# A change to a kernel

A Trainium2 kernel in Tile for eight cores. Each change is traced through the code before it is run; then its result is given, and at the end why.

## The inputs

From the reference program:

~~~python
D_MODEL = 1024
BATCH = 1
SEQ = 256
DEPTH = 2
N_MIXERS = 2
N_HEADS = 16
HEAD_DIM = D_MODEL // N_HEADS
MOBA_BLOCK = 256
MOBA_TOPK = 3
Q_CHUNK = 64
CONV_WIDTH = 31
D_FF = 2816
N_SUB = 3
N_ATTN = (DEPTH + 1) // 2
N_CONV = DEPTH // 2
EPS = 1e-6
kernel_name = "moba_conformer_conv_hybrid_adaln"
_drawn_inputs = setup_float32
def setup_float32(seed: int = 0) -> dict:
    key = jax.random.key(0)
    ks = jax.random.split(key, 24)
    D = D_MODEL
    nrm = lambda k, shape, fan_in: jax.random.normal(k, shape, jnp.float32) * (fan_in ** -0.5)
    small = lambda k, shape, s: jax.random.normal(k, shape, jnp.float32) * s
    return {
        "x": jax.random.normal(ks[0], (BATCH, SEQ, D), jnp.float32),
        "c": jax.random.normal(ks[1], (BATCH, D), jnp.float32),
        "norm_g": 1.0 + small(ks[2], (DEPTH, N_SUB, D), 0.02),
        "ada_w": nrm(ks[3], (DEPTH, D, N_SUB * 3 * D), D),
        "ada_b": small(ks[4], (DEPTH, N_SUB * 3 * D), 0.02),
        "ffn_w_in": nrm(ks[5], (DEPTH, 2, D, 2 * D_FF), D),
        "ffn_w_out": nrm(ks[6], (DEPTH, 2, D_FF, D), D_FF),
        "attn_w_qkv": nrm(ks[7], (N_ATTN, D, 3 * N_HEADS * HEAD_DIM), D),
        "attn_g_q": 1.0 + small(ks[8], (N_ATTN, HEAD_DIM), 0.02),
        "attn_g_k": 1.0 + small(ks[9], (N_ATTN, HEAD_DIM), 0.02),
        "attn_w_o": nrm(ks[10], (N_ATTN, N_HEADS * HEAD_DIM, D), N_HEADS * HEAD_DIM),
        "conv_w_pw1": nrm(ks[11], (N_CONV, D, 2 * D), D),
        "conv_b_pw1": small(ks[12], (N_CONV, 2 * D), 0.02),
        "conv_w_dw": nrm(ks[13], (N_CONV, CONV_WIDTH, D), CONV_WIDTH),
        "conv_b_dw": small(ks[14], (N_CONV, D), 0.02),
        "conv_ln_g": 1.0 + small(ks[15], (N_CONV, D), 0.02),
        "conv_ln_b": small(ks[16], (N_CONV, D), 0.02),
        "conv_w_pw2": nrm(ks[17], (N_CONV, D, D), D),
        "conv_b_pw2": small(ks[18], (N_CONV, D), 0.02),
    }
def setup_float32(seed=0):
    import zlib
    import numpy as np
    out = dict(_drawn_inputs(seed))
    spreads = {}
    factors = {'norm_g': 3.196,
     'attn_g_q': 8.0,
     'attn_g_k': 8.0,
     'conv_b_pw1': 8.0,
     'conv_b_dw': 6.927,
     'conv_ln_g': 8.0,
     'conv_ln_b': 8.0,
     'conv_b_pw2': 5.934}
    for name, (base, spread) in spreads.items():
        noise = np.random.default_rng([zlib.crc32(name.encode()), seed]).standard_normal(out[name].shape)
        drawn = base * np.exp(spread * noise) if base else spread * noise
        out[name] = __import__('jax').numpy.asarray(drawn.astype(out[name].dtype))
    for name, factor in factors.items():
        out[name] = (out[name] * factor).astype(out[name].dtype)
    return out
def setup_inputs():
    return {k: jnp.asarray(v).astype(jnp.bfloat16) for k, v in setup_float32(0).items()}
~~~

## The kernel

This version passes the check below. Lines that stand in the diff are not repeated here, as marked.

~~~python
import numpy as np
import concourse.bass as bass
from concourse import mybir
BF = mybir.dt.bfloat16
HF = mybir.dt.float16
F32 = mybir.dt.float32
I32 = mybir.dt.int32
ALU = mybir.AluOpType
ACT = mybir.ActivationFunctionType
AX = mybir.AxisListType
# ... lines 11 to 18 stand in the diff
        "c": (None, ALL),
        "ada_w": (None, ALL, None),
        "ffn_w_out": (None, None, ALL, None),
        "attn_w_o": (None, ALL, None),
        "conv_w_pw2": (None, ALL, None),
        "conv_w_dw": (None, None, ALL),
        "conv_b_dw": (None, ALL),
    }
# ... lines 27 to 43 stand in the diff
    k = np.arange(256)[None, :]
    d = (k - 128 - q).astype(np.float32)
    d[d > 0] = -1e30
    slopes = np.array([2.0 ** (-8.0 * (h + 1) / 16) for h in range(16)], np.float32)
    sl = np.repeat(slopes.reshape(8, 1, 2), 128, axis=1).reshape(1024, 2)
    return d, np.ascontiguousarray(sl)
def kernel(tc, ins, outs):
    nc = tc.nc
    V, S, P, T = nc.vector, nc.scalar, nc.gpsimd, nc.tensor
    out = outs[0]
    dist_np, slope_np = alibi_tables()
    dist_d = nc.inline_tensor(dist_np, name="alibi_dist")
    slope_d = nc.inline_tensor(slope_np, name="alibi_slope")
    from contextlib import ExitStack
    with ExitStack() as st:
        W = st.enter_context(tc.sbuf_pool(name="wts", bufs=1))
        X = st.enter_context(tc.sbuf_pool(name="xch", bufs=1))
# ... lines 61 to 88 stand in the diff
            nc.sync.dma_start(out=x_raw[16 * h:16 * h + 16, :], in_=ins["x"][0, bass.ds(pid * 16 + 128 * h, 16), :])
        for i, nm in enumerate(("attn_g_q", "attn_g_k")):
            nc.sync.dma_start(out=st1[120 + i:121 + i, :].rearrange("o (u d) -> o u d", u=2),
                              in_=ins[nm][:, None, :].broadcast_to([1, 2, 64]))
        nc.sync.dma_start(out=st1[122:123, :], in_=ins["conv_b_dw"][:, :])
# ... lines 94 to 121 stand in the diff
        P.affine_select(out=ident[:], in_=ident[:], compare_op=ALU.not_equal, fill=1.0, base=0,
# ... lines 123 to 151 stand in the diff
        load_ada(3)
        load_wi(2)
        load_wo(2)
        load_ada(4)
        wp1 = W.tile([128, 8, 2, 128], BF, name="wp1")
# ... lines 157 to 200 stand in the diff
        identf = W.tile([128, 128], F32, name="identf")
        bg2 = W.tile([128, 1], F32, name="bg2")
        gqk = W.tile([128, 2], F32, name="gqk")
        bias = W.tile([128, 2, 256], F32, name="bias")
        diag = W.tile([128, 31, 128], HF, name="diag")
        ub = W.tile([128, 288], HF, name="ub")
        gb = W.tile([128, 8], F32, name="gb")
        def params1():
            p = ps_s()
            T.matmul(p[:, 0:125], st1[0:125, :], ident[0:125, 0:125], start=True, stop=True)
            S.copy(pst1[:, 0:125], p[:, 0:125])
            V.tensor_scalar(pst1[:, 72:120], pst1[:, 72:120], RS_C, None, ALU.mult)
        def params2():
            p = ps_s()
            T.matmul(p[:, 0:127], st2[0:127, :], ident[0:127, 0:127], start=True, stop=True)
            S.copy(pst2[:, 0:127], p[:, 0:127])
            V.tensor_scalar(pst2[:, 72:80], pst2[:, 72:80], RS_C, None, ALU.mult)
            V.tensor_scalar(pst2[:, 96:127], pst2[:, 96:127], 0.5, None, ALU.mult)
        def attn_prep():
            for hh in range(2):
                V.tensor_scalar(bias[:, hh, :], dist[:], slope[:, hh:hh + 1], -1.0, ALU.mult, ALU.mult)
            V.tensor_scalar(gqk[:, 0:1], pst1[:, 120:121], -0.125 * RS_C, None, ALU.mult)
            V.tensor_scalar(gqk[:, 1:2], pst1[:, 121:122], RS_C, None, ALU.mult)
        dn = [0]
        def mk_diag(n):
# ... lines 226 to 239 stand in the diff
                gt = W.tile([128, 8], F32, name=f"gt{j}")
                V.tensor_scalar(gt[:], m[:, 16:24], 0.5, None, ALU.mult)
                gate[j] = gt[:]
            if j == 4:
                V.tensor_tensor(gb[:], m[:, 16:24], pst2[:, 88:96], ALU.mult)
        def bc(a):
# ... lines 246 to 259 stand in the diff
            V.tensor_scalar(y[:].bitcast(I32), v.bitcast(I32), -0.5, RS_MAGIC, ALU.mult, ALU.add)
            V.tensor_tensor(a[:], y[:], y[:], ALU.mult)
            V.tensor_tensor(a[:], a[:], v, ALU.mult)
# ... lines 263 to 277 stand in the diff
            return xg
# ... lines 279 to 340 stand in the diff
        def attn(j, h):
            p = ps_up()
            sq = K.tile([128, 256], HF, name="qsq")
            for m in (1, 0):
# ... lines 345 to 351 stand in the diff
            vT = K.tile([128, 128], HF, name="vT")
            S.copy(vT[:], pvt[:, 0:128])
            pm = ps_s()
            T.matmul(pm[:], oner[:], epsr[:], start=True, stop=False)
            T.matmul(pm[:], hblk[:], sq[:], start=False, stop=True)
            pv = ps_s()
            T.matmul(pv[:, 0:128], vT[:], ident[:], start=True, stop=True)
            S.copy(vS[h][:], pv[:, 0:128])
            r = rsqrt(pm[:], [128, 256], "r4")
# ... lines 361 to 367 stand in the diff
            pe = K.tile([128, 2, 128 * nk], HF, name=f"pe{h}", bufs=1)
            sm = K.tile([128, 2], F32, name="sm")
            rs = K.tile([128, 2], F32, name="rs2")
            dg = K.tile([128, 2, 128], HF, name="dg")
            pcs = [ps_up(), ps_up()]
            for hh in range(2):
                for kb in range(nk):
                    T.matmul(pcs[hh][:, 128 * kb:128 * kb + 128], qT[64 * hh:64 * hh + 64, :], kT[kb][64 * hh:64 * hh + 64, :],
                             start=True, stop=True)
                V.tensor_tensor_reduce(sc[:, hh, :], pcs[hh][:, 0:128 * nk], bias[:, hh, 256 - 128 * nk:256], 1.0, 3e38,
                                       ALU.add, ALU.min, mn[:, hh:hh + 1])
                S.activation(pe[:, hh, :], sc[:, hh, :], ACT.Exp, scale=-1.0, bias=mn[:, hh:hh + 1], accum_out=sm[:, hh:hh + 1])
# ... lines 380 to 386 stand in the diff
                for kb in range(nk):
# ... lines 388 to 394 stand in the diff
                    T.matmul(po[64 * hh:64 * hh + 64, 0:128], vS[kb][:, 64 * hh:64 * hh + 64], pts[:, hh * nk + kb, :],
# ... lines 396 to 402 stand in the diff
            th = K.tile([128, 128], F32, name="cth")
            for m in (1, 0):
                for kt in range(8):
# ... lines 406 to 423 stand in the diff
            ps = ps_s()
            for r in range(8):
                T.matmul(ps[:, 0:16], ones[:], u[:, r, :], start=(r == 0), stop=(r == 7))
            mean = K.tile([128, 16], F32, name="mean")
            V.tensor_scalar(mean[:], ps[:, 0:16], 1.0 / 1024, None, ALU.mult)
            z = K.tile([128, 8, 16], F32, name="z")
            V.tensor_tensor(z[:], u[:], mean[:, None, :].broadcast_to([128, 8, 16]), ALU.subtract)
            m2 = K.tile([128, 16], F32, name="m2")
            V.tensor_tensor(m2[:], mean[:], mean[:], ALU.mult)
            pq = ps_s()
            for r in range(8):
                T.matmul(pq[:, 0:16], ones[:], sq[:, r, :], start=(r == 0), stop=(r == 7))
            var = K.tile([128, 16], F32, name="var")
            V.scalar_tensor_tensor(var[:], pq[:, 0:16], EPS, m2[:], ALU.add, ALU.subtract)
            V.tensor_tensor(z[:], z[:], bc(pst2[:, 72:80]), ALU.mult)
            r = rsqrt(var[:], [128, 16], "rs")
            V.tensor_tensor(z[:], z[:], r[:, None, :].broadcast_to([128, 8, 16]), ALU.mult)
            V.tensor_tensor(z[:], z[:], bc(pst2[:, 80:88]), ALU.add)
            tz = K.tile([128, 8, 16], F32, name="zth")
            S.activation(tz[:], z[:], ACT.Tanh, scale=0.5)
# ... lines 444 to 473 stand in the diff
                    yield from attn(j, h)
                elif j == 4:
                    yield from conv(j, h)
                else:
                    yield from ffn(j, (0, 0, 1, 2, 2, 3)[j], h)
                if j < 5:
                    yield from resid(j, h)
            yield from emit_out(h)
# ... lines 482 to 509 stand in the diff
~~~

## The check

Each version is built for the chip and then run in the instruction-level simulator with its race detector on. The run must end, and the outputs must be finite and agree with the reference within bounds. A version can fail by a data race, a semaphore race, a deadlock, NaN or inf, wrong values, a read of memory that it has not written, or a refusal by the build. The simulator fills memory that was never written with NaN and refuses most reads of bytes that still belong to an earlier tile. Tile gives a tile its slot at its first write; tiles of one tag take their slots in the order in which the code first writes them, while other ready work may be reordered; a deadlock over slots is found when the kernel is built. The race detector takes semaphore waits and drains, with what follows from them, as order. Queue order serves between TensorE's matmuls and transposes, except in the row-tile case below; on another engine it does not order a compute instruction's write after an earlier compute instruction's read, whatever the distance. It also counts as data races, when nothing orders them, two engines on one PSUM bank and 32-partition quadrant, reads included; two matmuls from different row tiles of one tiling mode into one bank and quadrant; and two Pool instructions in which different Q7 cores both read or both write the same 16 partitions, the cores being counted from each operand's start partition. A wait on an engine's compute instruction covers its earlier compute instructions. Most reads of SBUF or PSUM bytes last written under another tensor's name are refused, padding included.

## Change 1, to the kernel above

~~~diff
--- before.py
+++ after.py
@@ -11,8 +11,10 @@
 G = [list(range(8))]
 ALL = ("core_a", "core_b", "hbm")
 EPS = 1e-6
+EPS_HI, EPS_LO = 9.9837779998779296875e-07, 1e-6 - 9.9837779998779296875e-07
 RS_MAGIC, RS_M, RS_N, RS_C = float(0x5F3759DF), -3.334442, 4.997493, 0.37550926
 DEPTH = 3
+SLICE = 1.8
 MOD_GAP = (0, 8.0, 8.0, 8.0, 8.0, 8.0)
 def input_shard_spec():
     return {
@@ -27,17 +29,18 @@
 def merge(chains):
     ready = [t for t, _ in chains]
     gens = [g for _, g in chains]
+    urgent = [True] * len(gens)
     live = set(range(len(gens)))
-    free = 0.0
+    free, cur = 0.0, 0
     while live:
-        i = min(live, key=lambda k: (ready[k], k))
-        t = max(ready[i], free)
+        t = max(free, min(ready[k] for k in live))
+        i = min((k for k in live if ready[k] <= t), key=lambda k: (not urgent[k], k != cur, k))
         try:
-            pe, lat = gens[i].send(None)
+            pe, lat, urgent[i] = gens[i].send(None)
         except StopIteration:
             live.discard(i)
             continue
-        free = t + pe
+        free, cur = t + pe, i
         ready[i] = free + lat
 def alibi_tables():
     q = np.arange(128)[:, None]
@@ -61,28 +64,45 @@
         K = st.enter_context(tc.sbuf_pool(name="wrk", bufs=2))
         PS = st.enter_context(tc.psum_pool(name="ps", bufs=1))
         def ps_up():
-            return PS.tile([128, 512], F32, tag="up", bufs=4, name="ps_up")
+            return PS.tile([128, 512], F32, tag="up", bufs=3, name="ps_up")
         def ps_y():
-            return PS.tile([128, 512], F32, tag="y", bufs=2, name="ps_y")
+            return PS.tile([128, 256], F32, tag="y", bufs=3, name="ps_y")
         def ps_s():
             return PS.tile([128, 256], F32, tag="s", bufs=2, name="ps_s")
         c_raw = W.tile([128, 1], BF, name="c_raw")
         nc.scalar.dma_start(out=c_raw[:], in_=ins["c"][0, :].rearrange("(p o) -> p o", o=1))
         st1 = W.tile([128, 128], BF, name="st1")
         st2 = W.tile([128, 128], BF, name="st2")
-        nc.sync.dma_start(out=st1[0:72, :], in_=ins["ada_b"][0, :].rearrange("(r p) -> r p", p=128))
-        nc.sync.dma_start(out=st1[72:120, :], in_=ins["norm_g"].rearrange("l s (r p) -> (l s r) p", p=128))
         ada = []
+        bulk_q = []
+        chain = []
+        def bulk(out_, in_, us):
+            bulk_q.append((out_, in_, us))
+        def dep(d, on, why):
+            tc.add_manual_dep(d.ins, on.ins.name, mybir.DependencyInfo(
+                mybir.DependencyClass.Sync, mybir.DependencyReason.DATA), reason=why)
+        def bulk_go(us, after=None):
+            while bulk_q and us > 0:
+                out_, in_, t = bulk_q.pop(0)
+                us -= t
+                d = nc.sync.dma_start(out=out_, in_=in_)
+                if after is not None:
+                    dep(d, after, "behind the send")
+                elif len(chain) >= DEPTH:
+                    dep(d, chain[-DEPTH], "pace")
+                chain.append(d)
         def load_ada(j):
             t = W.tile([128, 3072], BF, tag="ada", bufs=3, name="ada")
             src = ins["ada_w"][j // 3, :, (j % 3) * 3072:(j % 3) * 3072 + 3072]
             for v in range(3):
                 if j == 0:
-                    nc.scalar.dma_start(out=t[:, 1024 * v:1024 * v + 1024], in_=src[:, 1024 * v:1024 * v + 1024])
+                    nc.sync.dma_start(out=t[:, 1024 * v:1024 * v + 1024], in_=src[:, 1024 * v:1024 * v + 1024])
                 else:
-                    bulk(t[:, 1024 * v:1024 * v + 1024], src[:, 1024 * v:1024 * v + 1024])
+                    bulk(t[:, 1024 * v:1024 * v + 1024], src[:, 1024 * v:1024 * v + 1024], 0.77)
             ada.append(t)
         load_ada(0)
+        nc.scalar.dma_start(out=st1[0:72, :], in_=ins["ada_b"][0, :].rearrange("(r p) -> r p", p=128))
+        nc.scalar.dma_start(out=st1[72:120, :], in_=ins["norm_g"].rearrange("l s (r p) -> (l s r) p", p=128))
         pid = nc.sync.partition_id()
         x_raw = W.tile([32, 1024], BF, name="x_raw")
         for h in range(2):
@@ -94,28 +114,21 @@
         nc.sync.dma_start(out=st1[123:125, :],
                           in_=ins["conv_b_pw1"].rearrange("o (m f) -> (o m) f", m=2)[:, bass.ds(pid * 128, 128)])
         wi, wo = [], []
-        chain = []
-        def bulk(out_, in_):
-            d = nc.sync.dma_start(out=out_, in_=in_)
-            if len(chain) >= DEPTH:
-                tc.add_manual_dep(d.ins, chain[-DEPTH].ins.name,
-                                  mybir.DependencyInfo(mybir.DependencyClass.Sync, mybir.DependencyReason.DATA), reason="pace")
-            chain.append(d)
         def load_wi(n):
             l, w = n // 2, n % 2
             t = W.tile([128, 8, 2, 352], BF, tag="wi", bufs=3, name=f"wi{n}")
             for kt in range(8):
                 src = ins["ffn_w_in"][l, w, kt * 128:(kt + 1) * 128, :].rearrange("p (two f) -> p two f", two=2)
-                bulk(t[:, kt], src[:, :, bass.ds(pid * 352, 352)])
+                bulk(t[:, kt], src[:, :, bass.ds(pid * 352, 352)], 0.52)
             wi.append(t)
         def load_wo(n):
             l, w = n // 2, n % 2
             t = W.tile([128, 3, 1024], BF, tag="wo", bufs=4, name=f"wo{n}")
             V.memset(t[0:32, 2, :], 0.0)
             src = ins["ffn_w_out"][l, w]
-            bulk(t[:, 0, :], src[0:128, :])
-            bulk(t[:, 1, :], src[128:256, :])
-            bulk(t[32:128, 2, :], src[256:352, :])
+            bulk(t[:, 0, :], src[0:128, :], 0.77)
+            bulk(t[:, 1, :], src[128:256, :], 0.77)
+            bulk(t[32:128, 2, :], src[256:352, :], 0.6)
             wo.append(t)
         ident = W.tile([128, 128], HF, name="ident")
         V.memset(ident[:], 0.0)
@@ -123,29 +136,33 @@
                         pattern=[[-1, 128]], channel_multiplier=1)
         ones = W.tile([128, 128], HF, name="ones")
         V.memset(ones[:], 1.0)
-        epsr = W.tile([1, 256], F32, name="epsr")
-        V.memset(epsr[:], EPS)
-        oner = W.tile([1, 128], F32, name="oner")
+        epsr = W.tile([2, 256], BF, name="epsr")
+        V.memset(epsr[:], EPS_LO)
+        V.memset(epsr[0:1, :], EPS_HI)
+        oner = W.tile([2, 128], BF, name="oner")
         V.memset(oner[:], 1.0)
-        load_wi(0)
-        load_ada(1)
-        load_wo(0)
-        nc.sync.dma_start(out=st2[0:72, :], in_=ins["ada_b"][1, :].rearrange("(r p) -> r p", p=128))
-        nc.sync.dma_start(out=st2[72:80, :], in_=ins["conv_ln_g"].rearrange("o (r p) -> (o r) p", p=128))
-        nc.sync.dma_start(out=st2[80:88, :], in_=ins["conv_ln_b"].rearrange("o (r p) -> (o r) p", p=128))
-        nc.sync.dma_start(out=st2[88:96, :], in_=ins["conv_b_pw2"].rearrange("o (r p) -> (o r) p", p=128))
-        nc.sync.dma_start(out=st2[96:127, :], in_=ins["conv_w_dw"][0])
+        warm = W.tile([128, 1], F32, name="warm")
+        S.activation(warm[:], ones[:, 0:1], ACT.Tanh)
         slope = W.tile([128, 2], F32, name="slope")
         nc.sync.dma_start(out=slope[:], in_=slope_d[bass.ds(pid * 128, 128), :])
+        load_wi(0)
+        load_wo(0)
+        load_ada(1)
+        dist = W.tile([128, 256], F32, name="dist")
+        bulk(dist[:], dist_d[:], 0.36)
+        bulk(st2[0:72, :], ins["ada_b"][1, :].rearrange("(r p) -> r p", p=128), 0.1)
+        bulk(st2[72:80, :], ins["conv_ln_g"].rearrange("o (r p) -> (o r) p", p=128), 0.05)
+        bulk(st2[80:88, :], ins["conv_ln_b"].rearrange("o (r p) -> (o r) p", p=128), 0.05)
+        bulk(st2[88:96, :], ins["conv_b_pw2"].rearrange("o (r p) -> (o r) p", p=128), 0.05)
+        bulk(st2[96:127, :], ins["conv_w_dw"][0], 0.1)
+        bulk_go(9.0)
         wqkv = W.tile([128, 8, 3, 128], BF, name="wqkv")
-        for k4 in range(4):
-            for m in range(3):
+        for m in (1, 0, 2):
+            for k4 in range(4):
                 src = ins["attn_w_qkv"][0, k4 * 256:(k4 + 1) * 256, :].rearrange("(kt p) f -> p kt f", p=128)
-                bulk(wqkv[:, 2 * k4:2 * k4 + 2, m, :], src[:, :, bass.ds(pid * 128 + m * 1024, 128)])
-        dist = W.tile([128, 256], F32, name="dist")
-        bulk(dist[:], dist_d[:])
+                bulk(wqkv[:, 2 * k4:2 * k4 + 2, m, :], src[:, :, bass.ds(pid * 128 + m * 1024, 128)], 0.36)
         wao = W.tile([128, 1024], BF, name="wao")
-        bulk(wao[:], ins["attn_w_o"][0])
+        bulk(wao[:], ins["attn_w_o"][0], 0.77)
         load_ada(2)
         load_wi(1)
         load_wo(1)
@@ -157,44 +174,46 @@
         for k2 in range(2):
             for m in range(2):
                 src = ins["conv_w_pw1"][0, k2 * 512:(k2 + 1) * 512, :].rearrange("(kt p) f -> p kt f", p=128)
-                bulk(wp1[:, 4 * k2:4 * k2 + 4, m, :], src[:, :, bass.ds(pid * 128 + m * 1024, 128)])
+                bulk(wp1[:, 4 * k2:4 * k2 + 4, m, :], src[:, :, bass.ds(pid * 128 + m * 1024, 128)], 0.72)
         wp2 = W.tile([128, 1024], BF, name="wp2")
-        bulk(wp2[:], ins["conv_w_pw2"][0])
+        bulk(wp2[:], ins["conv_w_pw2"][0], 0.77)
         load_ada(5)
         load_wi(3)
         load_wo(3)
-        rx_m = [X.tile([128, 8, 24], F32, name=f"rx_m{j}") for j in range(6)]
+        rx_m = [X.tile([128, 8, 24 if j else 16], F32, name=f"rx_m{j}") for j in range(6)]
         rx_h = [[X.tile([128, 8, 128], HF, name=f"rx_h{j}{h}") for h in range(2)] for j in range(6)]
         rx_y = [[X.tile([128, 8, 128], HF, name=f"rx_y{j}{h}") for h in range(2)] for j in range(6)]
         rx_c = [X.tile([128, 8, 16], HF, name=f"rx_c{h}") for h in range(2)]
         rx_z = [X.tile([128, 8, 16], HF, name=f"rx_z{h}") for h in range(2)]
         rx_o = [X.tile([128, 1024], BF, name=f"rx_o{h}") for h in range(2)]
-        shared = rx_m + sum(rx_h, []) + sum(rx_y, []) + rx_c + rx_z + rx_o
+        rx_g = X.tile([128, 8, 8], F32, name="rx_g")
+        shared = [rx_g] + rx_m + sum(rx_h, []) + sum(rx_y, []) + rx_c + rx_z + rx_o
         cc = st.enter_context(tc.collective(replica_groups=G, shared_outs=[t[:] for t in shared], sems=len(shared)))
         sem_of = {id(t): s for t, s in zip(shared, cc.sems)}
         EN = mybir.EngineType
         st.enter_context(tc.manual_schedule(engines={EN.PE, EN.Activation, EN.DVE, EN.Pool}))
-        def send(dst, src, **kw):
+        def send(dst, src, after=None, **kw):
             s = sem_of[id(dst)]
             inc = cc.remote_dma_broadcast_einops(dst[:], src, remote_sem=s, **kw)
             cc.wait_inc(s, inc, acquire=[dst[:]])
+            if after is not None:
+                bulk_go(SLICE, after)
         c_t = W.tile([128, 1], F32, name="c_t")
         S.activation(c_t[:], c_raw[:], ACT.Tanh, scale=0.5)
-        c_s = W.tile([128, 1], F32, name="c_s")
-        V.tensor_scalar(c_s[:], c_t[:], 0.5, 0.5, ALU.mult, ALU.add)
         c_f = W.tile([128, 1], F32, name="c_f")
-        V.tensor_tensor(c_f[:], c_s[:], c_raw[:], ALU.mult)
+        V.scalar_tensor_tensor(c_f[:], c_t[:], 1.0, c_raw[:], ALU.add, ALU.mult)
         c2 = W.tile([128, 2], HF, name="c2")
         V.tensor_copy(c2[:, 0:1], c_f[:])
         V.tensor_tensor(c2[:, 1:2], c_f[:], c2[:, 0:1], ALU.subtract)
         gp, shift, gate = [None] * 6, [None] * 6, [None] * 6
-        def mods_send(j):
+        def mods_send(j, lo=0, hi=24, dst=None):
             pm = ps_s()
-            for i in range(24):
-                T.matmul(pm[:, 2 * i:2 * i + 2], ada[j][:, 128 * i:128 * i + 128], c2[:], start=True, stop=True)
-            ms = K.tile([128, 24], F32, name="msend")
-            V.tensor_reduce(ms[:], pm[:, 0:48].rearrange("p (c two) -> p c two", two=2), AX.X, ALU.add)
-            send(rx_m[j], ms[:], repeat="R p f -> S p R f")
+            n = hi - lo
+            for i in range(n):
+                T.matmul(pm[:, 2 * i:2 * i + 2], ada[j][:, 128 * (lo + i):128 * (lo + i) + 128], c2[:], start=True, stop=True)
+            ms = K.tile([128, n], F32, name=f"msend{n}")
+            V.tensor_reduce(ms[:], pm[:, 0:2 * n].rearrange("p (c two) -> p c two", two=2), AX.X, ALU.add)
+            send(rx_m[j] if dst is None else dst, ms[:], repeat="R p f -> S p R f")
         pst1 = W.tile([128, 128], F32, name="pst1")
         pst2 = W.tile([128, 128], F32, name="pst2")
         hblk = W.tile([128, 128], HF, name="hblk")
@@ -226,14 +245,19 @@
             for t in range(dn[0], min(31, dn[0] + n)):
                 P.tensor_scalar(diag[:, t, :], ident[:], pst2[:, 96 + t:97 + t], None, ALU.mult)
             dn[0] += n
-        def mods_fin(j):
-            b = (pst1 if j < 3 else pst2)[:, 24 * (j % 3):24 * (j % 3) + 24]
-            m = W.tile([128, 24], F32, name=f"mod{j}")
-            V.tensor_reduce(m[:], rx_m[j][:].rearrange("p r c -> p c r"), AX.X, ALU.add)
-            V.tensor_tensor(m[:], m[:], b, ALU.add)
+        mod = [W.tile([128, 24], F32, name=f"mod{j}") for j in range(6)]
+        def mods_sum(j, rx, lo, hi):
+            b = (pst1 if j < 3 else pst2)[:, 24 * (j % 3) + lo:24 * (j % 3) + hi]
+            m = mod[j]
+            V.tensor_reduce(m[:, lo:hi], rx[:].rearrange("p r c -> p c r"), AX.X, ALU.add)
+            V.scalar_tensor_tensor(m[:, lo:hi], m[:, lo:hi], 0.5, b, ALU.mult, ALU.add)
+        def mods_pre(j):
+            m = mod[j]
             g = W.tile([128, 8], F32, name=f"gp{j}")
             V.scalar_tensor_tensor(g[:], m[:, 8:16], 1.0, pst1[:, 72 + 8 * j:80 + 8 * j], ALU.add, ALU.mult)
             gp[j], shift[j] = g, m[:, 0:8]
+        def mods_gate(j):
+            m = mod[j]
             if j == 1:
                 gate[j] = m[:, 16:24]
             else:
@@ -246,14 +270,13 @@
             return a[:, :, None].broadcast_to([128, 8, 16])
         def v3(t):
             return t.rearrange("p (k a) -> p k a", k=8)
-        xT = [W.tile([128, 128], F32, name=f"xT{h}") for h in range(2)]
+        xTT = W.tile([128, 256], F32, name="xT")
+        xT = [xTT[:, 128 * h:128 * h + 128] for h in range(2)]
         def load_xT():
             p = ps_s()
             for kt in range(8):
                 T.matmul(p[:, 32 * kt:32 * kt + 32], x_raw[:, 128 * kt:128 * kt + 128], ident[0:32, 0:32], start=True, stop=True)
-            pv = p[:].rearrange("p (k a) -> p k a", k=8)
-            for h in range(2):
-                V.tensor_copy(v3(xT[h][:]), pv[:, :, 16 * h:16 * h + 16])
+            V.tensor_copy(xTT[:].rearrange("p (h k a) -> p h k a", h=2, k=8), p[:].rearrange("p (k h a) -> p h k a", k=8, h=2))
         def rsqrt(v, shape, name):
             y = K.tile(shape, F32, name=name + "_y")
             a = K.tile(shape, F32, name=name + "_a")
@@ -263,15 +286,17 @@
             V.scalar_tensor_tensor(a[:], a[:], RS_M, a[:], ALU.add, ALU.mult)
             V.scalar_tensor_tensor(y[:], a[:], RS_N, y[:], ALU.add, ALU.mult)
             return y
-        stat = {}
-        def norm_a(j, h, x):
-            sq = K.tile([128, 128], HF, name="sq")
+        def norm_sq(x, n=128):
+            sq = K.tile([128, n], HF, name=f"sq{n}")
             S.activation(sq[:], x, ACT.Square, scale=1.0 / 32)
+            return sq
+        def norm_a(sq):
+            n = sq.shape[1] // 8
             p = ps_s()
-            T.matmul(p[:, 0:16], oner[:], epsr[:, 0:16], start=True, stop=False)
+            T.matmul(p[:, 0:n], oner[:], epsr[:, 0:n], start=True, stop=False)
             for kt in range(8):
-                T.matmul(p[:, 0:16], ones[:], sq[:, 16 * kt:16 * kt + 16], start=False, stop=(kt == 7))
-            stat[h] = p
+                T.matmul(p[:, 0:n], ones[:], sq[:].rearrange("p (h k a) -> p k h a", k=8, a=16)[:, kt], start=False, stop=(kt == 7))
+            return p[:, 0:n]
         def norm_b(j, h, x):
             xg = K.tile([128, 128], F32, name="xg")
             V.tensor_tensor(v3(xg[:]), v3(x), bc(gp[j]), ALU.mult)
@@ -279,62 +304,60 @@
         def norm_c(j, h, xg, r):
             V.tensor_tensor(v3(xg[:]), v3(xg[:]), r[:, None, :].broadcast_to([128, 8, 16]), ALU.mult)
             hs = K.tile([128, 128], HF, name="hs", bufs=3)
-            V.tensor_tensor(v3(hs[:]), v3(xg[:]), bc(shift[j]), ALU.add)
-            send(rx_h[j][h], hs[:], repeat="R p f -> S p R f")
+            last = V.tensor_tensor(v3(hs[:]), v3(xg[:]), bc(shift[j]), ALU.add)
+            send(rx_h[j][h], hs[:], after=last, repeat="R p f -> S p R f")
         def resid(j, h):
             p = ps_s()
-            T.matmul(p[:, 0:128], identf[:], xT[h][:], start=True, stop=False)
+            T.matmul(p[:, 0:128], identf[:], xT[h], start=True, stop=False)
             for r in range(8):
                 T.matmul(p[:, 0:128], ident[:], rx_y[j][h][:, r, :], start=False, stop=(r == 7))
             x = p[:, 0:128]
+            sq = norm_sq(x)
             xg = norm_b(j + 1, h, x)
-            norm_a(j + 1, h, x)
-            S.copy(xT[h][:], x)
-            yield 1.0, 0.2
-            r = rsqrt(stat[h][:, 0:16], [128, 16], "rs")
+            S.copy(xT[h], x)
+            yield 0.8, 0.45, True
+            r = rsqrt(norm_a(sq), [128, 16], "rs")
             norm_c(j + 1, h, xg, r)
-            yield 0.0, 3.6
+            yield 0.25, 3.9, False
         def hk(j, h, kt):
             return rx_h[j][h][:].rearrange("p r (k a) -> p k r a", k=8)[:, kt]
         def proj_send(j, h, g, lhs, rhs, nk):
             ys = K.tile([128, 8, 128], HF, name="ys", tag="ys", bufs=3)
             yv = ys[:].rearrange("p s (k a) -> p k s a", k=8)
             for q in range(4):
-                if q % 2 == 0:
-                    py = ps_y()
-                c0 = 256 * (q % 2)
+                py = ps_y()
                 for o in range(2):
                     for i in range(nk):
-                        T.matmul(py[:, c0 + 128 * o:c0 + 128 * o + 128], lhs(i, 2 * q + o), rhs(i), start=(i == 0), stop=(i == nk - 1))
-                src = py[:, c0:c0 + 256].rearrange("p (k s a) -> p k s a", k=2, s=8)
-                na = (0, 2, 0, 1)[q]
-                for o in range(na):
-                    S.activation(yv[:, 2 * q + o], src[:, o], ACT.Identity, scale=g[:, 2 * q + o:2 * q + o + 1])
-                if na < 2:
-                    V.tensor_tensor(yv[:, 2 * q + na:2 * q + 2], src[:, na:2],
-                                    g[:, 2 * q + na:2 * q + 2, None, None].broadcast_to([128, 2 - na, 8, 16]), ALU.mult)
+                        T.matmul(py[:, 128 * o:128 * o + 128], lhs(i, 2 * q + o), rhs(i), start=(i == 0), stop=(i == nk - 1))
+                src = py[:].rearrange("p (k s a) -> p k s a", k=2, s=8)
+                if q % 2 == 0:
+                    for o in range(2):
+                        S.activation(yv[:, 2 * q + o], src[:, o], ACT.Identity, scale=g[:, 2 * q + o:2 * q + o + 1])
+                else:
+                    last = V.tensor_tensor(yv[:, 2 * q:2 * q + 2], src,
+                                           g[:, 2 * q:2 * q + 2, None, None].broadcast_to([128, 2, 8, 16]), ALU.mult)
                 if q == 3:
-                    send(rx_y[j][h], ys[:], rearrange="R p S f -> S p R f")
-                yield 0.135 * nk, (2.3 if q == 3 else 0.0)
+                    send(rx_y[j][h], ys[:], after=last, rearrange="R p S f -> S p R f")
+                yield 0.135 * nk, (2.4 if q == 3 else 0.0), q == 3
         OFF = (0, 128, 224)
         def ffn(j, n, h):
-            pa, pb = ps_up(), ps_up()
             g = K.tile([128, 3, 128], HF, name="g")
-            for two, pp in ((0, pa), (1, pb)):
+            for two in range(2):
+                pp = ps_up()
                 for i in range(3):
                     for kt in range(8):
                         T.matmul(pp[:, 128 * i:128 * i + 128], wi[n][:, kt, two, OFF[i]:OFF[i] + 128], hk(j, h, kt),
                                  start=(kt == 0), stop=(kt == 7))
                     if i < 2:
-                        yield 0.54, 0.0
+                        yield 0.54, 0.0, False
                 if two == 0:
                     th = K.tile([128, 384], F32, name="th")
-                    S.activation(th[:], pa[:, 0:384], ACT.Tanh, scale=0.5)
+                    S.activation(th[:], pp[:, 0:384], ACT.Tanh, scale=0.5)
                     sg = K.tile([128, 384], F32, name="sg")
-                    V.scalar_tensor_tensor(sg[:], th[:], 1.0, pa[:, 0:384], ALU.add, ALU.mult)
-                    yield 0.54, 0.0
-            V.scalar_tensor_tensor(g[:].rearrange("p i t -> p (i t)"), sg[:], 0.5, pb[:, 0:384], ALU.mult, ALU.mult)
-            yield 0.54, 0.8
+                    V.scalar_tensor_tensor(sg[:], th[:], 1.0, pp[:, 0:384], ALU.add, ALU.mult)
+                    yield 0.54, 0.0, False
+            V.scalar_tensor_tensor(g[:].rearrange("p i t -> p (i t)"), sg[:], 0.5, pp[:, 0:384], ALU.mult, ALU.mult)
+            yield 0.54, 0.8, False
             yield from proj_send(j, h, gate[j], lambda i, o: wo[n][:, i, 128 * o:128 * o + 128], lambda i: g[:, i, :], 3)
         kT = [W.tile([128, 128], HF, name=f"kT{h}") for h in range(2)]
         vS = [W.tile([128, 128], HF, name=f"vS{h}") for h in range(2)]
@@ -345,7 +368,7 @@
                 for kt in range(8):
                     T.matmul(p[:, 128 * m:128 * m + 128], wqkv[:, kt, m, :], hk(j, h, kt), start=(kt == 0), stop=(kt == 7))
                 S.activation(sq[:, 128 * m:128 * m + 128], p[:, 128 * m:128 * m + 128], ACT.Square, scale=0.125)
-                yield 0.54, 0.0
+                yield 0.54, 0.0, False
             pvt = ps_s()
             for kt in range(8):
                 T.matmul(pvt[:, 0:128], wqkv[:, kt, 2, :], hk(j, h, kt), start=(kt == 0), stop=(kt == 7))
@@ -361,7 +384,7 @@
             qT = K.tile([128, 128], HF, name="qT")
             V.scalar_tensor_tensor(kT[h][:], p[:, 128:256], gqk[:, 1:2], r[:, 128:256], ALU.mult, ALU.mult)
             V.scalar_tensor_tensor(qT[:], p[:, 0:128], gqk[:, 0:1], r[:, 0:128], ALU.mult, ALU.mult)
-            yield 1.3, 3.0
+            yield 0.8, 3.2, True
             nk = h + 1
             sc = K.tile([128, 2, 128 * nk], F32, name=f"sc{h}", bufs=1)
             mn = K.tile([128, 2], F32, name="mn")
@@ -380,7 +403,7 @@
             for hh in range(2):
                 V.reciprocal(rs[:, hh:hh + 1], sm[:, hh:hh + 1])
                 V.tensor_scalar(dg[:, hh, :], ident[:], rs[:, hh:hh + 1], None, ALU.mult)
-            yield 0.14 * nk, 2.0
+            yield 0.14 * nk, 2.0, True
             pt = ps_up()
             pts = K.tile([128, 2 * nk, 128], HF, name=f"pts{h}", bufs=1)
             for hh in range(2):
@@ -388,7 +411,7 @@
                     i = hh * nk + kb
                     T.matmul(pt[:, 128 * i:128 * i + 128], pe[:, hh, 128 * kb:128 * kb + 128], dg[:, hh, :], start=True, stop=True)
             S.copy(pts[:].rearrange("p i t -> p (i t)"), pt[:, 0:256 * nk])
-            yield 0.14 * nk, 0.8
+            yield 0.14 * nk, 0.8, True
             po = ps_s()
             for hh in range(2):
                 for kb in range(nk):
@@ -396,7 +419,7 @@
                              start=(kb == 0), stop=(kb == nk - 1))
             o = K.tile([128, 128], HF, name="o")
             V.tensor_copy(o[:], po[:, 0:128])
-            yield 0.14 * nk, 0.5
+            yield 0.14 * nk, 0.5, True
             yield from proj_send(j, h, gate[j], lambda i, oo: wao[:, 128 * oo:128 * oo + 128], lambda i: o[:], 1)
         def conv(j, h):
             p = ps_up()
@@ -406,18 +429,18 @@
                     T.matmul(p[:, 128 * m:128 * m + 128], wp1[:, kt, m, :], hk(j, h, kt), start=(kt == 0), stop=(kt == 7))
                 if m == 1:
                     S.activation(th[:], p[:, 128:256], ACT.Tanh, scale=0.5, bias=bg2[:])
-                    yield 0.54, 0.0
+                    yield 0.54, 0.0, False
             aa = K.tile([128, 128], F32, name="caa")
             V.tensor_scalar(aa[:], p[:, 0:128], pst1[:, 123:124], None, ALU.add)
             V.scalar_tensor_tensor(ub[:, 30 + 128 * h:158 + 128 * h], th[:], 1.0, aa[:], ALU.add, ALU.mult)
-            yield 0.54, 0.9
+            yield 0.54, 0.9, False
             pc = ps_up()
             for t in range(31):
                 T.matmul(pc[:, 0:128], diag[:, t, :], ub[:, 128 * h + t:128 * h + t + 128], start=(t == 0), stop=(t == 30))
             cs = K.tile([128, 128], HF, name="cs")
             S.activation(cs[:], pc[:, 0:128], ACT.Identity, bias=pst1[:, 122:123])
             send(rx_c[h], cs[:].rearrange("p (s a) -> p s a", s=8), rearrange="R p S f -> S p R f")
-            yield 2.1, 1.8
+            yield 2.1, 1.8, True
             u = rx_c[h]
             sq = K.tile([128, 8, 16], HF, name="usq")
             S.activation(sq[:], u[:], ACT.Square, scale=1.0 / 32)
@@ -444,30 +467,29 @@
             zs = K.tile([128, 8, 16], HF, name="zs")
             V.scalar_tensor_tensor(zs[:], tz[:], 1.0, z[:], ALU.add, ALU.mult)
             send(rx_z[h], zs[:], rearrange="R p S f -> S p R f")
-            V.tensor_tensor(v3(xT[h][:]), v3(xT[h][:]), bc(gb), ALU.add)
-            yield 0.6, 5.5
+            V.tensor_tensor(v3(xT[h]), v3(xT[h]), bc(gb), ALU.add)
+            yield 0.6, 5.5, False
             zr = rx_z[h][:].rearrange("p r a -> p (r a)")
             yield from proj_send(j, h, gate[j], lambda i, oo: wp2[:, 128 * oo:128 * oo + 128], lambda i: zr, 1)
         def emit_out(h):
             p = ps_s()
-            T.matmul(p[:, 0:128], identf[:], xT[h][:], start=True, stop=False)
+            T.matmul(p[:, 0:128], identf[:], xT[h], start=True, stop=False)
             for r in range(8):
                 T.matmul(p[:, 0:128], ident[:], rx_y[5][h][:, r, :], start=False, stop=(r == 7))
             xb = K.tile([128, 128], BF, name="xb")
             V.tensor_copy(xb[:], p[:, 0:128])
-            yield 0.8, 0.4
+            yield 0.8, 0.4, True
             ob = K.tile([16, 1024], BF, name="ob", tag="ys", bufs=3)
             for q in range(4):
-                if q % 2 == 0:
-                    po = ps_y()
-                c0 = 256 * (q % 2)
+                po = ps_y()
+                c0 = 0
                 for k in range(2):
                     kt = q * 2 + k
                     T.matmul(po[0:16, c0 + 128 * k:c0 + 128 * k + 128], xb[:, 16 * kt:16 * kt + 16], ident[:], start=True, stop=True)
                 (V.tensor_copy if q % 2 else S.copy)(ob[:, 256 * q:256 * q + 256], po[0:16, c0:c0 + 256])
             send(rx_o[h], ob[:], repeat="R p f -> S (R p) f")
             nc.sync.dma_start(out=out[0, 128 * h:128 * h + 128, :], in_=rx_o[h][:])
-            yield 0.6, 0.0
+            yield 0.6, 0.0, False
         def half(h):
             for j in range(6):
                 if j == 1:
@@ -482,28 +504,35 @@
         def mods():
             for j in range(1, 6):
                 mods_send(j)
-                yield 0.6, 4.0
+                yield 0.6, 4.0, True
                 if j == 1:
                     params2()
                     attn_prep()
                     V.tensor_scalar(bg2[:], pst1[:, 124:125], 0.5, None, ALU.mult)
-                mods_fin(j)
+                mods_sum(j, rx_m[j], 0, 24)
+                mods_pre(j)
+                mods_gate(j)
                 mk_diag(8)
-                yield 0.0, MOD_GAP[j]
-        mods_send(0)
+                yield 0.0, MOD_GAP[j], True
+        mods_send(0, 0, 16)
+        mods_send(0, 16, 24, rx_g)
         load_xT()
+        params1()
+        sq0 = norm_sq(xTT[:], 256)
+        r0 = rsqrt(norm_a(sq0), [128, 32], "rs0")
+        mods_sum(0, rx_m[0], 0, 16)
+        mods_pre(0)
+        for h in range(2):
+            xg = norm_b(0, h, xT[h])
+            norm_c(0, h, xg, r0[:, 16 * h:16 * h + 16])
+        mods_sum(0, rx_g, 16, 24)
+        mods_gate(0)
         V.tensor_copy(identf[:], ident[:])
         V.memset(hblk[:], 0.0)
         V.memset(hblk[0:64, 0:64], 1.0)
         V.memset(hblk[64:128, 64:128], 1.0)
         V.memset(ub[:, 0:30], 0.0)
-        params1()
-        rs0 = []
-        for h in range(2):
-            norm_a(0, h, xT[h][:])
-            rs0.append(rsqrt(stat[h][:, 0:16], [128, 16], "rs"))
-        mods_fin(0)
-        for h in range(2):
-            xg = norm_b(0, h, xT[h][:])
-            norm_c(0, h, xg, rs0[h])
-        merge([(0.0, half(0)), (0.8, half(1)), (4.0, mods())])
+        pw = ps_up()
+        for i in range(30):
+            T.matmul(pw[:, 0:128], ident[:], ident[:], start=True, stop=True)
+        merge([(0.0, half(0)), (0.8, half(1)), (5.0, mods())])
~~~

### Trace

1. The diff, in order.
   - Header: EPS_HI/EPS_LO, SLICE = 1.8.
   - `merge`: urgency flag, `cur` preference, three-value yields.
   - PSUM: `up` 4 to 3, `y` 2 to 3 at [128,256], `s` 2.
   - Loads: `bulk` now only queues (out, in, us); `bulk_go` issues, with a dep on `after` or on the chain.
   - `ada_b`/`norm_g` move to the scalar queue; `epsr`/`oner` become two-row BF; `warm` is added; the load order changes.
   - `rx_m0` narrows to 16 columns and `rx_g` is added; `send` takes `after`.
   - c2 loses a factor 0.5, and `mods_sum` gains it.
   - `xTT` joins both halves; `norm_sq`/`norm_a` split; `proj_send` takes one `py` per q; `ffn` allocates its `pp` tiles one at a time.
   - Start-up is reordered, and 30 warm matmuls go into an `up` tile.

2. PSUM space. `up` takes 3 banks, `y` 3 (1 KiB padded to a bank), `s` 2: exactly the 8 that the Trainium skill's PSUM page gives. This fits.

3. Can three `up` slots deadlock? In the first trips half 0 holds u0 across two yields, and half 1 takes u1 and u2 and finishes both before half 0 resumes. Half 0 then ends u0 with `sg` and takes a freed slot. `py` never crosses a yield. No cycle appears there.

4. Epsilon. 9.98378e-07 is 67/64 · 2^-20, exact in bf16. Row 1 holds EPS_LO, and row 0 is overwritten by the second memset. The K=2 product gives their sum. Both rows are written before the read, so this closes.

5. The factor of c. (tanh+1)·c is twice silu(c); `V.scalar_tensor_tensor(m[:, lo:hi], m[:, lo:hi], 0.5, b, ...)` halves the sum before the bias. The algebra agrees. For j=0 columns 0 to 15 come through `rx_m[0]` and 16 to 23 through `rx_g`, so all 24 are filled.

6. `norm_a` with n=256 covers sq as (h k a) viewed "p k h a": for each kt, 2×16 columns into `p[:, 0:32]`. `load_xT` writes the same order. This closes.

7. Deferred loads: is each `bulk` issued before the code that reads its tile? Queue costs: wi0 4.16, wo0 2.14, ada1 2.31, dist 0.36 total 8.97; `bulk_go(9.0)` then also takes st2[0:72]. The rest goes out only in `send(..., after=last)`, at 1.8 per call, with no carry: items pop while us > 0. The two `norm_c` calls before `merge` are s1 and s2; s1 takes the remaining st2 and 5 wqkv pieces, s2 5 or 6 more (0.36·5 equals 1.8 up to rounding).

8. Later slices:
   - s3: the rest of wqkv, wao, ada2[0] (either rounding ends here).
   - s4: ada2[1], ada2[2], wi1[0].
   - s5: wi1[1..4].
   - s6: wi1[5..7], wo1[0].
   - s7: wo1[1], wo1[2], ada3[0].
   - s8: ada3[1], ada3[2], wi2[0].
   - s9: wi2[1..4].
   - s10: wi2[5..7], wo2[0].
   - s11: wo2[1], wo2[2], ada4[0].
   - s12: ada4[1], ada4[2], wp1[0].
   - s13: wp1[1..3], costing 2.16.
   - s14: wp2 0.77 (1.03 left), ada5[0] (0.26 left), ada5[1] (−0.51), stop.
   - ada5[2] therefore waits for s15.

9. The order of readers follows from running `merge`. First trips: half 0 runs two ffn steps to 1.08; half 1 is urgent, and as `cur` runs all six to 4.32. Half 0 runs two more to 5.40, then mods sends j=1 (ada1 already issued), ending 6.0, ready 10.0. Half 0 finishes its ffn at 7.08. Half 1 projects to 8.70 (s3), half 0 to 10.32 (s4). Mods finishes j=1 at 10.32, ready 18.32. Residuals give s5 (ends 12.60) and s6 (ends 14.22).

10. Middle trips. Half 1 starts attn at 16.5 and ends its third step at 18.38; mods sends j=2 there, after s4 completed ada2, and is ready at 22.98. Half 0 runs its three attn steps 18.98 to 20.86, so kT[0] precedes half 1's scores at 21.58. Mods finishes j=2 at 22.98, ready 30.98. Projections end 26.26 (s7) and 28.40 (s8); half 1's residual ends 30.16 (s9). Half 0's residual begins at 30.8 and ends 31.6; mods sends j=3 at 31.6, after s8, ready 36.2; s10 ends 32.45.

11. Half 1's j=2 ffn starts 34.06. Mods finishes j=3 at 36.22, ready 44.22. Half 1 ends ffn at 37.30, half 0 at 40.54; projections end 42.16 (s11) and 43.78 (s12). Mods sends j=4 at 44.22: ada4 was completed by s12, a narrow but real order. It ends 44.82, ready 48.82. Residuals: half 1 ends 46.32 (s13), ready 50.22; half 0 ends 47.82 (s14), ready 51.72. Mods finishes j=4 at 48.82 and is ready at 56.82.

12. Last modulation. Half 1 runs six j=3 ffn steps 50.22 to 53.46, half 0 53.46 to 56.70. Half 1's projection q=0 runs 56.70 to 57.105 and yields not urgent. At 57.105 mods is ready and urgent, so `mods_send(5)` is written now. s15 lies in q == 3 of that projection, three steps later. The call loops i = 0..23 over `ada[j][:, 128 * (lo + i):...]`; i = 16..23 read columns 2048 to 3071, precisely ada5[2], whose DMA has not been emitted.

13. Does anything order that DMA first? Dependencies come from the order of the code: the matmul precedes the write, so the write waits for the read instead. `conv`'s sends carry no `after`, and none has run. `ada` has bufs=3, so ada5 replaces an earlier modulation's tile; those last 1024 columns still hold that tile's bytes. The read is independent of timing on the chip, since `merge` fixes it at build time.

14. Remaining places: wi2/wo2 (s11) precede j=3, and wp1 and wp2 precede conv. Neither offers an earlier failure. The forecast is a read of stale bytes by the j=5 modulation matmuls, certain on every schedule and met before any wrong output could be compared.

Verdict before the run: it reads memory that it has not written, or goes out of bounds (chance of passing: 4 in 100).

### Result

The version read memory that it had not written, or went out of bounds.

~~~text
concourse.bass_interp.WorkerFailure: Worker process crashed during simulation: 1 (exit code 1), 2 (exit code 1), 3 (exit code 1), 4 (exit code 1), 5 (exit code 1), 6 (exit code 1), 7 (exit code 1), 8 (exit code 1)
Worker 1 raised RuntimeError: Attempt to read data for sbuf tensor ada_175 (id: 32) accessed memory that's potentially conflicting with
- ada_164 (line 95, id: 23)
(The other workers' errors are in this exception's `raised`, and on stderr.)
~~~

## Trying a fix

Steps 12 and 13 found it: `ada_175` (id 32) fits ada5 and `ada_164` (id 23) ada2, nine tiles earlier on its slot. Every modulation needs its whole tile issued first; a guard in `mods` supplies that for all five and keeps the slices.

~~~diff
--- before.py
+++ after.py
@@ -77,4 +77,5 @@
         bulk_q = []
         chain = []
+        ada_end = []
         def bulk(out_, in_, us):
             bulk_q.append((out_, in_, us))
@@ -101,4 +102,5 @@
                     bulk(t[:, 1024 * v:1024 * v + 1024], src[:, 1024 * v:1024 * v + 1024], 0.77)
             ada.append(t)
+            ada_end.append(len(chain) + len(bulk_q))
         load_ada(0)
         nc.scalar.dma_start(out=st1[0:72, :], in_=ins["ada_b"][0, :].rearrange("(r p) -> r p", p=128))
@@ -504,4 +506,6 @@
         def mods():
             for j in range(1, 6):
+                while len(chain) < ada_end[j]:
+                    bulk_go(0.01)
                 mods_send(j)
                 yield 0.6, 4.0, True
~~~

`chain` counts issued loads, so the loop writes ada5[2] before the matmuls, which then wait for it; its slot waits only for ada2's past readers. The load paces on an older load, so no cycle is added. By the slice count wi3 then ends at s17 and wo3 at s18, before the last ffn. The convolution and output stages, not yet simulated in this version, could still hide a race or a value error, but none shows. Chance of passing: 87 in 100.

The patched version passed the check.

The pass confirms that the last piece of ada5 came too late and that the earlier loads sufficed; it was not run on a chip. The patch cures the fault and gives up only that piece's place behind a send. With it popped by the guard, "wi3 then ends at s17 and wo3 at s18" is false: they end at s16 and s17. The weights of `wi`, `wo`, `wqkv`, `wp1` and others still rest on unguarded slice counts.

## Why change 1 failed

Tile takes dependencies from the order of the code, so a load orders a reader only if its `dma_start` is written first. The earlier kernel's `bulk` called `dma_start` at once, and every write preceded its reader. By the code, a chip would multiply by ada2's old gate columns, giving a wrong `gate[5]` (not run). The rule comes from code order and the message.

The trace in hindsight. The forecast was right. Step 12 decided it, resting on the slices of steps 7 and 8 and the clock of steps 9 to 11. Recounted: 8.97 before st2[0:72]; slice fourteen 1.8 − 0.77 − 0.77 − 0.77 = −0.51; `mods` ready at 48.82 + 8.0 = 56.82, while half 1's q == 0 step ends at 57.105. The rounding doubt of step 7 does not matter: both branches end slice three on ada2[0]. Step 6 gives `norm_a` the n=256 that is `norm_sq`'s argument; in `norm_a` n is 256 // 8 = 32, which its `p[:, 0:32]` already uses.

To carry over. When loads are moved into a queue that is drained in budgeted slices, add up which piece each slice issues and run the build-time scheduler to every reader: a reader written before its load reads whatever the slot holds, an earlier tile's bytes or memory never written.
